# A change to a kernel

A Trainium2 kernel in raw Bass. Each change is traced through the code before it is run; then its result is given, and at the end why.

## The inputs

From the reference program:

~~~python
D_MODEL = 1024
BATCH = 1
SEQ = 512
DEPTH = 2
D_MIX = D_MODEL
W_CONV = D_MIX // 4
W_GLA = D_MIX // 4
W_MLA = D_MIX // 4
W_CFM = D_MIX // 4
SC_WIDTH = 3
GLA_HEADS = 4
GLA_DV = W_GLA // GLA_HEADS
GLA_DK = GLA_DV // 2
GLA_LOWRANK = 16
GLA_TAU = 16.0
GLA_CHUNK = 64
MLA_HEADS = 4
MLA_V_DIM = W_MLA // MLA_HEADS
MLA_NOPE = 64
MLA_ROPE = 32
MLA_Q_RANK = 256
MLA_KV_RANK = 128
ROPE_BASE = 10000.0
Q_BLOCK = 128
CFM_WIDTH = 31
D_FF = 2816
FFN_CONV_WIDTH = 3
DN_ALPHA = (2.0 * DEPTH) ** 0.25
DN_BETA = (8.0 * DEPTH) ** -0.25
EPS = 1e-5
SPLIT_SIZES = (
    W_CONV, W_CONV, W_CONV,
    GLA_HEADS * GLA_DK, GLA_HEADS * GLA_DK, W_GLA, W_GLA,
    GLA_LOWRANK, GLA_LOWRANK,
    MLA_Q_RANK, MLA_KV_RANK, MLA_ROPE,
    2 * W_CFM,
)
D_IN = sum(SPLIT_SIZES)
CHUNK = 64
N_MEM = 256
ROPE_THETA = 10000.0
LN_EPS = 1e-5
POOL_GROUPS = 4
POOL_GROUP_DIM = 128
POOL_WINDOWS = (2, 4, 8, 16)
POOL_WIDTH = POOL_GROUPS * POOL_GROUP_DIM
ATT_HEADS = 8
ATT_HEAD_DIM = 64
def setup_inputs(seed=0):
    out = dict(first_inputs(seed))
    for name, value in second_inputs(seed + 1).items():
        if name != "x":
            out[name + "_2"] = value
    return out
def setup_inputs(seed=0):
    import zlib
    import numpy as np
    out = dict(_drawn_inputs(seed))
    spreads = {}
    factors = {'b_gla_a': 5.862,
     'g_gla_head': 10.802,
     'g_mla_q': 5.06,
     'g_cfm_ln': 16.157,
     'b_cfm_ln': 11.242,
     'b_in_2': 6.198,
     'pool_scale_2': 8.989}
    for name, (base, spread) in spreads.items():
        noise = np.random.default_rng([zlib.crc32(name.encode()), seed]).standard_normal(out[name].shape)
        drawn = base * np.exp(spread * noise) if base else spread * noise
        out[name] = __import__('jax').numpy.asarray(drawn.astype(out[name].dtype))
    for name, factor in factors.items():
        out[name] = (out[name] * factor).astype(out[name].dtype)
    return out
~~~

## The kernel

This version passes the check below. Parts that the changes do not touch are left out, as marked.

~~~python
from contextlib import ExitStack
import concourse.bass as bass
from concourse import mybir
P = 128
S = 512
NT = S // P
D = 1024
KC = D // P
L = 2
F32 = mybir.dt.float32
F32R = mybir.dt.float32r
I32 = mybir.dt.int32
# ... lines 13 to 16 left out
ADD, SUB, MUL, MAX, MIN = ALU.add, ALU.subtract, ALU.mult, ALU.max, ALU.min
# ... lines 18 to 22 left out
D_FF = 2816
FC = D_FF // P
# ... lines 25 to 27 left out
MH, NOPE, ROPE, MD = 4, 64, 32, 96
R0 = NOPE
MLA_SCALE = MD ** -0.5
NE, NG = 16, 4
# ... lines 32 to 37 stand in the diff
N_KONST = K_TURN + 4 * P
N_ANGLES = 96
# ... lines 40 to 57 left out
    for k, (first, half) in enumerate(((0, 16), (16, 16), (32, 32), (64, 32))):
# ... lines 59 to 216 left out
    def __init__(self, name, sem, step=1):
        self.name, self.sem, self.step = name, sem, step
        self.counts = COUNTS.get(name, (0, 0, 0))
        self.paced = sum(TURNS[n].get(name, 0) for n in PACED)
        self.first = (0, self.counts[0], self.counts[0] + L * self.counts[1])
    def at(self, lane, k):
        layer_is = self.counts[lane.block]
        if lane.block == 2 and self.paced:
            layer_is -= self.paced * TURN_MAX
            k = lane.past * self.paced + k
        return lane.layer * (layer_is * self.step) + (self.first[lane.block] + k) * self.step
    def up(self, lane):
        lane.raised[self] = lane.raised.get(self, 0) + 1
        return self.step
    def last(self, lane, back=0):
        k = lane.raised[self] - back
        if lane.turn is not None:
            k = lane.turn[1] * TURNS.get(lane.turn[0], {}).get(self.name, 0) + k
        return self.at(lane, k)
class Lane:
    def __init__(self, eng, began):
        self.eng, self.began = eng, began
        self.enter(0, 0)
    def enter(self, block, layer):
        self.block, self.layer, self.raised, self.turn = block, layer, {}, None
# ... lines 242 to 246 left out
        self.turn, self.begun = (name, reg), dict(self.raised)
    def loop_end(self, count):
        name, _ = self.turn
# ... lines 250 to 254 left out
        self.turn = None
# ... lines 256 to 258 left out
    def alone(self, value):
        value = self.eng.to_reg(value) if self.block else value
        self.eng.wait_ge(self.began, 1)
        return value
class Stream:
    PER = (0, 96, 92)
    def __init__(self, sb, sem):
        self.raw = [sb(f"unit_raw{i}", [P, 1024], F32) for i in range(RAW)]
        self.hi = [sb(f"unit_hi{i}", [P, 1024], F32R) for i in range(SPLIT)]
        self.lo = [sb(f"unit_lo{i}", [P, 1024], F32R) for i in range(SPLIT)]
        self.loaded = [sem(f"unit_loaded{i}") for i in range(RAW)]
        self.hi_made = sem("unit_hi_made")
# ... lines 271 to 276 stand in the diff
        if pool is not None:
# ... lines 278 to 284 stand in the diff
        sp.eng.wait_ge(self.split, sp.alone(self.number(sp, j, turn, size) + 1))
        for dst, src in parts:
            sp.eng.dma_start(dst, src).then_inc(self.loaded[j % RAW], 16)
# ... lines 288 to 309 stand in the diff
        return self.hi[j % SPLIT], self.lo[j % SPLIT]
    def hi_is(self, pe, j, turn=0, size=RAW):
        return self.number(pe, j, turn, size) + 1
# ... lines 313 to 319 stand in the diff
             for w, e in ((0, s), (2, s - 1), (1, s)) if 0 <= e < NE
             for k in range(4)]
    AT = {unit: n for n, unit in enumerate(UNITS)}
    def __init__(self, sem, raw, hi, lo):
        self.raw, self.hi, self.lo = raw, hi, lo
        self.loaded = [sem(f"feed_loaded{i}") for i in range(self.RAW // 2)]
        self.hi_made, self.split, self.done = sem("feed_hi_made"), sem("feed_split"), sem("feed_done")
    def number(self, lane, n):
        return lane.layer * len(self.UNITS) + n
    def prime(self, pool, pe):
        if pool is not None:
            for _ in range(self.RAW):
                pool.nop().then_inc(self.split, 1)
        if pe is not None:
            for _ in range(self.SPLIT):
                pe.nop().then_inc(self.done, 1)
    def load(self, sp, n, src):
# ... lines 337 to 339 left out
        sp.eng.wait_ge(self.split, sp.alone(self.number(sp, n) + 1))
        sp.eng.dma_start(dst, src).then_inc(self.loaded[n % self.RAW // 2], 16)
    def high(self, act, n):
        laps = act.layer * (len(self.UNITS) // self.RAW) + n // self.RAW + 1
        act.eng.wait_ge(self.loaded[n % self.RAW // 2], laps * 32)
        act.eng.wait_ge(self.done, self.number(act, n) + 1)
        act.eng.activation(self.hi[n % self.SPLIT], self.raw[n % self.RAW], ACT.Copy).then_inc(self.hi_made, 1)
    def low(self, dve, n):
        dve.eng.wait_ge(self.hi_made, self.number(dve, n) + 1)
        dve.eng.tensor_tensor(self.lo[n % self.SPLIT], self.raw[n % self.RAW],
                              self.hi[n % self.SPLIT].bitcast(F32), SUB).then_inc(self.split, 1)
    def hi_is(self, lane, n):
        return self.number(lane, n) + 1
    def split_is(self, lane, n):
        return self.number(lane, n) + 1 + self.RAW
# ... lines 355 to 357 left out
    pe.matmul(out, wh, xh, start=first, stop=False)
    pe.matmul(out, wh, xl, start=False, stop=False)
def triple(pe, out, wh, wl, xh, xl, first, last):
    pe.matmul(out, wh, xh, start=first, stop=False)
    pe.matmul(out, wh, xl, start=False, stop=False)
    return pe.matmul(out, wl, xh, start=False, stop=last)
def flat(ap):
    return ap.rearrange("p a b -> p (a b)")
def over(ap, shape):
    return ap.broadcast_to(shape)
def build(nc, t, out):
    ctx = ExitStack()
    with ctx:
        def sb(name, shape, dt=F32, to=ctx):
            return to.enter_context(nc.sbuf_tensor(name, shape, dt))
        def sem(name):
            return ctx.enter_context(nc.semaphore(name))
# ... lines 375 to 378 left out
        xT_hi = sb("xT_hi", [P, KC, S], F32R)
        xT_lo = sb("xT_lo", [P, KC, S], F32R)
        ring = Stream(sb, sem)
        konst = sb("konst", [P, K_END])
        gb = sb("gb", [P, 2, D])
# ... lines 384 to 391 left out
        mv = sb("mv", [P, NT, 2])
        sd = sb("sd", [P, NT])
        rs = sb("rs", [P, NT])
        pcol = sb("pcol", [P, 224])
        gaup = sb("gaup", [32, 2, P])
        eps, unit1 = small[:, 0:1], small[:, 1:2]
        ident = konst[:, K_ID:K_ID + P]
        bank = [ctx.enter_context(nc.psum_tensor(f"bank{i}", [P, S], F32)) for i in range(8)]
# ... lines 400 to 405 stand in the diff
        scp = s1("scp", [P, 2, S + 2])
# ... lines 407 to 414 left out
        over_c = ExitStack()
        pm = [sb(f"pm{i}", [P, S], F32, over_c) for i in range(2)]
        pT = [sb(f"pT{i}", [P, NT, P], F32, over_c) for i in range(2)]
        og2 = sb("og2", [P, NT, W], F32, over_c)
        over_c.close()
        c_hi, c_lo = s1("c_hi", [P, 3, S], F32R), s1("c_lo", [P, 3, S], F32R)
# ... lines 421 to 432 stand in the diff
        qh = gb[:, :, :].rearrange("p a (b n) -> p (a b) n", n=S)
        kdT = proj[:, 6:8, :].rearrange("p a (c n) -> p (a c) n", n=P)
        ya = [proj[:, 1, :], proj[:, 4, :]]
        spare = flat(glu[:])[:, 0:NT * W]
        ffn = ExitStack()
        s4 = lambda name, shape, dt=F32: sb(name, shape, dt, ffn)
        g_hi, g_lo = s4("g_hi", [P, FC, S], F32R), s4("g_lo", [P, FC, S], F32R)
# ... lines 440 to 442 left out
        v_step, a_step = signal("v_step"), signal("a_step")
        set_up = signal("set_up")
        tab_arg, tab_sin, tab_mm, tab_ev = signal("tab_arg"), signal("tab_sin"), signal("tab_mm"), signal("tab_ev")
        gb_ld = signal("gb_ld", 16)
        norm_var, norm_sd, norm_z = signal("norm_var"), signal("norm_sd"), signal("norm_z")
# ... lines 448 to 467 left out
        up_ev, up_cv, up_act, up_val, up_hi, up_lo = (signal(n) for n in (
# ... lines 469 to 471 left out
        block = ctx.enter_context(nc.Block())
        def norm_v(V, n, last_unit, summed=None):
            def sums(i):
                if summed:
                    summed(i)
                if last_unit is None:
                    return
                if i < NT - 1:
                    V.eng.wait_ge(tile_sum.sem, tile_sum.at(V, (NT - 1) * n + i + 1))
                else:
                    V.eng.wait_ge(ring.done, ring.products(V, last_unit))
                for x in range(2):
                    c = slice(x * S, x * S + S)
                    V.eng.scalar_tensor_tensor(h[:, i, c], h[:, i, c], ALPHA, bank[2 * i + x][:], MUL, ADD).then_inc(v_step.sem, v_step.up(V))
            def moments(i):
                for x in range(2):
                    V.eng.bn_stats(stats[:, i, x, :], h[:, i, x * S:x * S + S]).then_inc(v_step.sem, v_step.up(V))
            def variance(i):
                V.eng.wait_ge(v_step.sem, V.alone(v_step.last(V)))
                V.eng.bn_aggr(mv[:, i, :], flat(stats[:, i, :, :])).then_inc(norm_var.sem, norm_var.up(V))
            def low(i):
                for x in range(2):
                    V.eng.wait_ge(norm_hi.sem, norm_hi.at(V, 2 * (NT * n + i) + x + 1))
# ... lines 495 to 509 stand in the diff
                if i + 1 < NT:
                    V.eng.wait_ge(v_step.sem, v_step.last(V, 1))
                    moments(i + 1)
# ... lines 513 to 515 left out
                V.eng.scalar_tensor_tensor(h[:, i, :], h[:, i, :], rs[:, i:i + 1], gb[:, 1, :], MUL, ADD).then_inc(norm_z.sem, norm_z.up(V))
# ... lines 517 to 520 left out
            low(NT - 1)
        def norm_a(A, n):
            def deviation(i):
                A.eng.wait_ge(norm_var.sem, norm_var.at(A, NT * n + i + 1))
                A.eng.activation(sd[:, i:i + 1], mv[:, i, 1:2], ACT.Sqrt, bias=eps).then_inc(norm_sd.sem, norm_sd.up(A))
            def high(i):
                for x in range(2):
# ... lines 528 to 538 stand in the diff
                T.eng.wait_ge(norm_z.sem, norm_z.at(T, NT * n + i + 1))
                for x in range(2):
# ... lines 541 to 544 left out
        def load_gb(A, g_row, b_row):
            A.eng.dma_start(gb[:, 0, :], over(g_row, [P, D])).then_inc(gb_ld.sem, gb_ld.up(A))
            A.eng.dma_start(gb[:, 1, :], over(b_row, [P, D])).then_inc(gb_ld.sem, gb_ld.up(A))
        def row(name, layer):
            return t[name][bass.ds(layer, 1), :]
        def chunk(T, units, j, out_bank, cols=slice(0, P), turn=0, size=RAW, kc=KC, n=S, src=None):
            wh, wl = (w[j % SPLIT][:, 0:kc * P].rearrange("p (k c) -> p k c", c=P) for w in (units.hi, units.lo))
            xh, xl = src or ([xT_hi[:, k, :] for k in range(kc)], [xT_lo[:, k, :] for k in range(kc)])
            T.eng.wait_ge(units.hi_made, units.hi_is(T, j, turn, size))
            for k in range(kc):
                two_of_three(T.eng, out_bank[:, 0:n], wh[:, k, :], xh[k], xl[k], k == 0)
            T.eng.wait_ge(units.split, units.split_is(T, j, turn, size))
            for k in range(kc):
                last = T.eng.matmul(out_bank[:, 0:n], wl[:, k, :], xh[k], start=False, stop=k == kc - 1)
            last.then_inc(units.done, 1)
# ... lines 560 to 564 left out
        U_UQ, U_UKV, U_GV, U_OUT, U_UP, U_DOWN = 6, 8, 10, 22, 30, 74
        U_OF = [0, 1, 2, 3, 4, 5, 7, 9] + list(range(14, 22))
        CHUNK_BANK = [k % 2 for k in range(6)] + [0, 1] + [(k + 1) % 2 for k in range(8, 14)] + [0, 0]
        WIDTH1 = {U_UQ: 768, U_UKV: 512}
        GV_BANK = (0, 5, 6, 7)
        HEAD_BANK = (2, 3, 6, 7)
        OUT_ORDER = (2, 3, 4, 5, 6, 7, 0, 1)
# ... lines 572 to 574 left out
        BEGUN = [("gv", j, 4) for j in range(4)] + [("chunk", k, 6) for k in range(8, 14)] + [("mean", 0, 1), ("chunk", 14, 6), ("var", 0, 1), ("chunk", 15, 6)]
        TAPS0 = 8
# ... lines 577 to 582 stand in the diff
            return ring.raw[j % RAW][:, :].rearrange("p (k c) -> p k c", c=P)
        def loads1(E):
# ... lines 585 to 588 left out
            for j in range(U_OUT):
# ... lines 590 to 608 left out
            with E.eng.Fori(0, FC // 2) as i:
                for s in range(4):
                    dst, j = cols3(U_UP + s), i * 2 + s // 2 + FC * (s % 2)
                    ring.load(E, U_UP + s, [(dst[:, x:x + 4, :], up[:, x:x + 4, bass.ds(j * P, P)]) for x in (0, 4)], turn=i)
            rows_unit(E, U_DOWN, FC, t["w_ffn_down"], l)
        def rows_unit(E, first, count, w, l, order=None):
            w = w[bass.ds(l, 1)].rearrange("o (k p) n -> (o p) k n", p=P)
            for k in range(count):
                dst = ring.raw[(first + k) % RAW]
# ... lines 618 to 628 stand in the diff
            for j in range(U_DOWN + SPLIT, U_DOWN + FC):
                ring.low(G, j)
# ... lines 631 to 640 stand in the diff
                    if hi:
                        T.eng.matmul(o, x_hi[:, row, c], wh[:, n], start=k == 0, stop=False)
                        T.eng.matmul(o, x_lo[:, row, c], wh[:, n], start=False, stop=False)
                    if lo:
                        last = T.eng.matmul(o, x_hi[:, row, c], wl[:, n], start=False, stop=k == count - 1)
                return last if lo else None
            if late:
                for k in range(SPLIT):
                    ready(k)
                    T.eng.wait_ge(ring.split, ring.split_is(T, first + k))
                    for i in range(2, NT):
                        passes(k, i, True, True)
                late()
                for k in range(SPLIT):
# ... lines 655 to 661 stand in the diff
                    ready(k)
                T.eng.wait_ge(ring.hi_made, ring.hi_is(T, first + k))
                for i in range(NT):
                    passes(k, i, True, False)
                T.eng.wait_ge(ring.split, ring.split_is(T, first + k))
# ... lines 667 to 690 stand in the diff
                last = T.eng.matmul(bank[b][:], mean_of[:], sq[:, i, :], start=i == 0, stop=i == n - 1)
            last.then_inc(rms_mm.sem, rms_mm.up(T))
# ... lines 693 to 698 left out
        def tensor1(T):
            pe = T.eng
            T.eng.wait_ge(norm_lo.sem, norm_lo.at(T, 0))
            def projected(k):
                o, j = bank[CHUNK_BANK[k]][:], U_OF[k]
                wh, wl = (w[j % SPLIT][:].rearrange("p (k c) -> p k c", c=P) for w in (ring.hi, ring.lo))
# ... lines 705 to 712 left out
                T.eng.wait_ge(ring.hi_made, ring.hi_is(T, j))
# ... lines 714 to 717 left out
                T.eng.wait_ge(ring.split, ring.split_is(T, j))
# ... lines 719 to 724 left out
            def values(j):
                wh, wl = ring.weights(T, U_GV + j)
# ... lines 727 to 802 left out
            wh, wl = ring.weights(T, U_UQ)
            wh, wl = (w[:, 0:768].rearrange("p (k n) -> p k n", k=2) for w in (wh, wl))
# ... lines 805 to 822 left out
            wh, wl = ring.weights(T, U_UKV)
# ... lines 824 to 827 left out
            wh, wl = (w[:, 0:S].rearrange("p (h n) -> p h n", h=MH)[:, :, NOPE:P] for w in (wh, wl))
# ... lines 829 to 877 left out
            def rows_ready(k):
                s, count = ((tok_lo, 2), (tok_lo, 4), (y_lo, 2), (y_lo, 4))[k // 2]
                T.eng.wait_ge(s.sem, s.at(T, count))
                if k == 0:
                    T.eng.wait_ge(m_or.sem, m_or.at(T, 4))
                    T.eng.wait_ge(g_oev.sem, g_oev.at(T, 8))
# ... lines 884 to 890 stand in the diff
                for s in range(4):
                    if s == 2:
# ... lines 893 to 899 stand in the diff
            for i, src in enumerate(srcs):
                A.eng.activation(sq[:, i, :], src, ACT.Square).then_inc(rms_sq.sem, rms_sq.up(A))
        def rstd_a(A, r, b, scale=1.0):
# ... lines 903 to 908 left out
        def gain_a(A, first, dst, src):
            for i in range(2):
                A.eng.wait_ge(y_val.sem, y_val.at(A, first + i + 1))
                A.eng.activation(xT_hi[:, dst + i, :], src[i], ACT.Copy, scale=col(G_BR + dst + i)).then_inc(y_hi.sem, y_hi.up(A))
# ... lines 913 to 915 left out
        def tok_hi_a(A, n, dst):
            for x in range(2):
                A.eng.wait_ge(tok_tr.sem, tok_tr.at(A, 2 * n + x + 1))
                A.eng.activation(xT_hi[:, dst + x, :], bank[2 + x][:], ACT.Copy, scale=col(G_BR + dst + x)).then_inc(tok_hi.sem, tok_hi.up(A))
        def scalar1(A):
# ... lines 921 to 1007 left out
            for n in range(17):
                if n:
# ... lines 1010 to 1012 left out
                    act.activation(flat(pT[(n - 1) % 2][:]), bank[B_TR][:], ACT.Copy).then_inc(at_te.sem, at_te.up(A))
# ... lines 1014 to 1020 left out
                for what, k, _ in BEGUN[ended:begun_by(pieces)]:
                    if what == "chunk":
                        evicted(k)
                    elif what == "gv":
                        unit_done(U_GV + k)
                        if k == 3:
                            for i in range(NT):
                                act.activation(gvgg[:, i, 0:W], bank[GV_BANK[i]][:, 0:W], ACT.Copy).then_inc(gv_ev.sem, gv_ev.up(A))
# ... lines 1029 to 1031 left out
            rstd_a(A, 2, 1)
            for what, k, _ in BEGUN[ended:]:
# ... lines 1034 to 1039 stand in the diff
            A.eng.wait_ge(a_step.sem, a_step.last(A))
            squares_a(A, [u[:, i, :] for i in range(2)])
# ... lines 1042 to 1047 left out
            squares_a(A, ya)
            rstd_a(A, 4, 0)
# ... lines 1050 to 1058 stand in the diff
                    q, x = s // 2, s % 2
                    ring.high(A, U_UP + SPLIT + s, turn=i)
                    act.activation(cv[x][:], bank[s][:], ACT.Copy, scale=tap_of(i, s, 1)).then_inc(up_ev.sem, up_ev.up(A))
                    if x:
# ... lines 1063 to 1065 left out
                        act.activation(g_hi[:, bass.ds(i * 2 + q, 1), :], bank[2 * q][:].unsqueeze(1), ACT.Copy).then_inc(up_hi.sem, up_hi.up(A))
# ... lines 1067 to 1070 left out
        def tap_of(i, s, tap):
            first = W_UP + 22 * (s % 2) + s // 2 + tap * 44
            return flat(pcol[:, first:].rearrange("p (n a) -> p n a", a=1)[:, bass.ds(i * 2, 1), :])
        def gain_v(V, first, dst, src):
            for i in range(2):
                V.eng.wait_ge(y_hi.sem, y_hi.at(V, first + i + 1))
                V.eng.scalar_tensor_tensor(xT_lo[:, dst + i, :], src[i], col(G_BR + dst + i),
                                                  xT_hi[:, dst + i, :].bitcast(F32), MUL, SUB).then_inc(y_lo.sem, y_lo.up(V))
        def tok_ms_v(V, w, src):
            V.eng.tensor_tensor(spare, flat(src[:]), flat(src[:]), MUL).then_inc(v_step.sem, v_step.up(V))
# ... lines 1081 to 1083 left out
        def tok_y_v(V, k, src):
            V.eng.wait_ge(tok_sd.sem, tok_sd.at(V, k))
            V.eng.reciprocal(gst[:, 32:36], gst[:, 16:20]).then_inc(v_step.sem, v_step.up(V))
# ... lines 1087 to 1094 left out
        def vector1(V):
# ... lines 1096 to 1143 left out
            turn = u[R0:MD, 1, :]
# ... lines 1145 to 1313 left out
        U2_IW, U2_V, U2_MK, U2_PW, U2_MV, U2_G, U2_OUT, U2_R = 5, 14, 26, 30, 31, 35, 83, 91
# ... lines 1315 to 1327 left out
        b_hi, b_lo = s5("b_hi", [P, 12, S], F32R), s5("b_lo", [P, 4, S], F32R)
# ... lines 1329 to 1331 left out
        d_lo = s5("d_lo", [P, 4, S], F32R)
        ranked = s5("ranked", [P, 4 * S])
        up = s5("up", [P, 4, S])
# ... lines 1335 to 1337 left out
        bm_lo = s5("bm_lo", [P, 4, S], F32R)
# ... lines 1339 to 1351 left out
        late = ExitStack()
# ... lines 1353 to 1401 left out
        gt_sig, gt_use, mg_hi, mg_lo, rt_sc, rt_oh, rt_rank, rt_dest, be_ok, rt_tr, slot_oh, slot_mm = (signal(n) for n in (
            "gt_sig", "gt_use", "mg_hi", "mg_lo", "rt_sc", "rt_oh", "rt_rank", "rt_dest", "be_ok", "rt_tr", "slot_oh", "slot_mm"))
        x_tr, x_hi, x_lo, act_h, h_val, h_tr, h_hi, h_lo, y_ev, yg_use = (signal(n) for n in (
            "x_tr", "x_hi", "x_lo", "act_h", "h_val", "h_tr", "h_hi", "h_lo", "y_ev", "yg_use"))
        ov_begin, ov_products, ov_read, ov_val = (signal(n) for n in ("ov_begin", "ov_products", "ov_read", "ov_val"))
        ov_wt, ov_x, ov_st = (signal(n, 16) for n in ("ov_wt", "ov_x", "ov_st"))
        h_st, rb_ld = (signal(n, 16) for n in ("h_st", "rb_ld"))
# ... lines 1409 to 1414 stand in the diff
            def wide(j, c):
                dst = cols3(j)
                ring.load(E, j, [(dst[:, x:x + 4, :], w[:, x:x + 4, c:c + P]) for x in (0, 4)])
            def pairs(j0, src, c0):
                for j in range(4):
                    dst = ring.raw[(j0 + j) % RAW][:, :].rearrange("p (k n) -> p k n", k=2)
# ... lines 1421 to 1464 left out
            E.eng.wait_ge(be_ok.sem, E.alone(be_ok.at(E, 1)))
# ... lines 1466 to 1468 left out
            with sp.Fori(0, NOV) as bb:
                E.loop("sp_moe", bb)
                with E.eng.If(bb < E.turns):
                    e = sp.value_load(bei[0:1, bass.ds(bb, 1)], min_val=0, max_val=NE - 1)
                    le = sp.snap(l * NE + e)
                    E.eng.wait_ge(feed.split, E.alone(feed.split_is(E, len(Feed.UNITS) - 1)))
                    E.eng.wait_ge(ov_begin.sem, E.alone(ov_begin.at(E, bb * 2)))
# ... lines 1476 to 1484 left out
        def splits2(G):
            g = G.eng
            widths = {U2_IW: 64, U2_PW: S}
            for j in range(U2_G):
                ring.part(G, j, width=widths.get(j, 1024))
# ... lines 1490 to 1496 stand in the diff
            G.eng.wait_ge(y_zero.sem, G.alone(y_zero.at(G, 0)))
            def gather(e):
                if e >= 2:
                    G.eng.wait_ge(x_tr.sem, G.alone(x_tr.at(G, 2 * (e - 1))))
                if e:
                    G.eng.wait_ge(xb_ld.sem, G.alone(xb_ld.at(G, e)))
# ... lines 1503 to 1505 left out
            def store(e):
                G.eng.wait_ge(y_ev.sem, G.alone(y_ev.at(G, 2 * e + 2)))
                if e:
                    G.eng.wait_ge(y_st.sem, G.alone(y_st.at(G, e)))
# ... lines 1510 to 1518 left out
            G.eng.wait_ge(y_st.sem, G.alone(y_st.at(G, NE)))
            G.eng.wait_ge(be_ok.sem, G.alone(be_ok.at(G, 1)))
# ... lines 1521 to 1547 left out
        def tensor2(T):
# ... lines 1549 to 1579 left out
            for c in range(ROPED):
# ... lines 1581 to 1585 left out
                if c == 4:
                    wh, wl = (w[:, 0:64].rearrange("p (k c) -> p k c", k=KC) for w in ring.weights(T, U2_IW))
# ... lines 1588 to 1602 left out
            for j in range(4):
                wh, wl = ring.weights(T, U2_V + j)
# ... lines 1605 to 1624 left out
            wh, wl = (w[:, 0:S].rearrange("p (g e) -> p g e", g=4) for w in ring.weights(T, U2_PW))
# ... lines 1626 to 1630 left out
            for j in range(4):
                wh, wl = ring.weights(T, U2_MV + j)
# ... lines 1633 to 1651 left out
            def passes(j, kc, ah, al, o):
                wh, wl = (w[j % SPLIT][:, 0:kc * P].rearrange("p (k c) -> p k c", c=P) for w in (ring.hi, ring.lo))
                T.eng.wait_ge(ring.hi_made, ring.hi_is(T, j))
                for k in range(kc):
                    two_of_three(pe, o, wh[:, k, :], ah[k], al[k], k == 0)
                    if k % 2:
                        yield
                T.eng.wait_ge(ring.split, ring.split_is(T, j))
                for k in range(kc):
                    last = pe.matmul(o, wl[:, k, :], ah[k], start=False, stop=k == kc - 1)
                    if k == kc - 1:
                        last.then_inc(ring.done, 1)
                    if k % 4 == 3:
                        yield
# ... lines 1666 to 1710 left out
            for s in range(NT * AH + 5):
# ... lines 1712 to 1735 left out
                if s >= 5 and (s - 5) % AH == AH - 1:
                    i = (s - 5) // AH
                    T.eng.wait_ge(a_or.sem, a_or.at(T, i + 1))
                    for c in range(4):
                        last = pe.transpose(bank[6 + i % 2][:, c * P:c * P + P], otok[:, c * P:c * P + P], ident)
# ... lines 1741 to 1747 stand in the diff
            for k in range(KC):
                last = triple(pe, bank[0][0:NE, :], wh[:, k, :], wl[:, k, :], xT_hi[:, k, :], xT_lo[:, k, :], k == 0, k == 7)
            last.then_inc(ring.done, 1)
            T.eng.wait_ge(rt_sc.sem, T.alone(rt_sc.at(T, 1)))
# ... lines 1752 to 1756 left out
            pe.matmul(bank[1][:, NT * NE:2 * NT * NE], ones[:], flat(oh[:, 2, :, :]), start=True, stop=True).then_inc(rt_rank.sem, rt_rank.up(T))
# ... lines 1758 to 1775 left out
            def up_unit(w, e, k):
                n = Feed.AT[w, e, k]
                wh, wl = (b[n % Feed.SPLIT].rearrange("p (k n) -> p k n", k=2) for b in (feed.hi, feed.lo))
# ... lines 1779 to 1787 left out
            def down_unit(e, k):
                n = Feed.AT[2, e, k]
                wh, wl = feed.hi[n % Feed.SPLIT], feed.lo[n % Feed.SPLIT]
# ... lines 1791 to 1826 left out
            with pe.Fori(0, NOV) as bb:
                T.loop("t_moe", bb)
                with T.eng.If(bb < T.turns):
                    T.eng.wait_ge(ov_x.sem, ov_x.at(T, bb + 1))
                    _, last = rows_turned(xb[0])
# ... lines 1832 to 1854 left out
        def scalar2(A):
# ... lines 1856 to 1936 left out
            for i in range(NT):
                pieces += M_PIECES[18 + i]
                A.eng.wait_ge(tok_tr.sem, tok_tr.at(A, i + 1))
                act.activation(b_hi[:, 8:12, i * P:i * P + P], bank[6 + i % 2][:].rearrange("p (c n) -> p c n", c=4), ACT.Copy).then_inc(tok_hi.sem, tok_hi.up(A))
                sigmoids(sigmoids_by(pieces))
            for s in range(NT * AH + 3):
# ... lines 1943 to 1949 left out
                if 0 < s <= NT * AH:
# ... lines 1951 to 1955 left out
                    act.activation(flat(apT[k % 2])[:, 0:nk], bank[4 + k % 2][:, 0:nk], ACT.Copy).then_inc(at_te.sem, at_te.up(A))
                if s >= 3 and (s - 3) % AH == AH - 1:
                    i = (s - 3) // AH
                    A.eng.wait_ge(a_ot.sem, a_ot.at(A, i + 1))
# ... lines 1960 to 1968 stand in the diff
            act.dma_start(row128[:], t["konst"][:, K_END:K_END + P]).then_inc(rb_ld.sem, rb_ld.up(A))
            A.eng.wait_ge(ring.done, ring.products(A, U2_R))
            act.activation(scT[:], bank[0][0:NE, :], ACT.Sigmoid).then_inc(rt_sc.sem, rt_sc.up(A))
            def x_high(e):
                for y in range(2):
                    A.eng.wait_ge(x_tr.sem, x_tr.at(A, 2 * e + y + 1))
                    act.activation(xbT_hi[e % 2][:, 4 * y:4 * y + 4, :], bank[y][:].rearrange("p (k t) -> p k t", k=4), ACT.Copy).then_inc(x_hi.sem, x_hi.up(A))
            def hidden_high(e):
                A.eng.wait_ge(h_tr.sem, h_tr.at(A, e + 1))
                act.activation(flat(hT_hi[:]), bank[4][:], ACT.Copy).then_inc(h_hi.sem, h_hi.up(A))
# ... lines 1979 to 1981 left out
            for n in range(Feed.SPLIT, len(Feed.UNITS) + Feed.SPLIT):
# ... lines 1983 to 1987 left out
                if (w, k) == (0, 3):
                    A.eng.wait_ge(feed.done, feed.products(A, n - Feed.SPLIT))
# ... lines 1990 to 2016 left out
        def vector2(V):
# ... lines 2018 to 2239 left out
            number = konst[:, K_BNO:K_BNO + NE]
# ... lines 2241 to 2437 left out
        def _(sp):
# ... lines 2439 to 2442 left out
        def _(pool):
            program(Lane(pool, began), "gpsimd")
        @block.tensor
        def _(pe):
            program(Lane(pe, began), "tensor")
        @block.scalar
        def _(act):
            program(Lane(act, began), "scalar")
        @block.vector
        def _(dve):
# ... lines 2453 to 2474 left out
~~~

## The check

Each version is built for the chip and then run in the instruction-level simulator with its race detector on. The run must end, and the outputs must be finite and agree with the reference within bounds. A version can fail by a data race, a semaphore race, a deadlock, NaN or inf, wrong values, a read of memory that it has not written, or a refusal by the build. The simulator fills memory that was never written with NaN and refuses most reads of bytes that still belong to an earlier tile.

## Change 1, to the kernel above

~~~diff
--- before.py
+++ after.py
@@ -32,6 +32,7 @@
 NOV = 2 * S // P
 NB = NOV + NE
 RAW, SPLIT = 4, 2
+HELD = 6
 K_ID, K_SWA, K_SWB, K_TRF, K_TRB, K_HEAD, K_BLK, K_FREQ, K_CNT, K_REV, K_TOK, K_BNO, K_END = (
     0, 128, 256, 384, 512, 640, 644, 900, 904, 968, 984, 1000, 1026)
 K_TURN = K_END + P
@@ -271,6 +272,24 @@
         self.split = sem("unit_split")
         self.done = sem("unit_done")
         self.base = (0, 0, L * self.PER[1])
+        self.homes, self.early = {}, {}
+    def hold(self, block, first, after, buffers):
+        count = len(buffers) // 2
+        for q in range(count):
+            self.homes[block, first + q] = buffers[2 * q], buffers[2 * q + 1]
+            self.early[block, first + q] = first + q - SPLIT - after[q]
+        if first + count < self.PER[block]:
+            following = [(block, first + count), (block, first + count + 1)]
+        else:
+            following = [(1, 0), (1, 1), (2, 0), (2, 1)]
+        for unit in following:
+            self.early[unit] = count
+    def pair(self, block, j, turn=0):
+        slot = self.hi[j % SPLIT], self.lo[j % SPLIT]
+        return self.homes.get((block, j), slot) if isinstance(turn, int) and turn == 0 else slot
+    def free(self, lane, j, turn=0, size=RAW):
+        early = self.early.get((lane.block, j), 0) if isinstance(turn, int) and turn == 0 else 0
+        return self.number(lane, j, turn, size) + 1 + HELD - early
     def number(self, lane, j, turn=0, size=RAW):
         return lane.layer * self.PER[lane.block] + turn * size + (self.base[lane.block] + j)
     def prime(self, pool, pe):
@@ -278,7 +297,7 @@
             for _ in range(RAW):
                 pool.nop().then_inc(self.split, 1)
         if pe is not None:
-            for _ in range(SPLIT):
+            for _ in range(SPLIT + HELD):
                 pe.nop().then_inc(self.done, 1)
     def load(self, sp, j, parts, turn=0, size=RAW):
         assert len(parts) == 2
@@ -288,22 +307,22 @@
     def part(self, pool, j, turn=0, size=RAW, width=1024):
         n = self.number(pool, j, turn, size)
         laps = pool.layer * (self.PER[pool.block] // RAW) + turn * (size // RAW) + (self.base[pool.block] + j) // RAW
-        raw, hi, lo = self.raw[j % RAW][:, 0:width], self.hi[j % SPLIT][:, 0:width], self.lo[j % SPLIT][:, 0:width]
+        raw, hi, lo = (b[:, 0:width] for b in (self.raw[j % RAW], *self.pair(pool.block, j, turn)))
         pool.eng.wait_ge(self.loaded[j % RAW], laps * 32 + 32)
-        pool.eng.wait_ge(self.done, pool.alone(n + 1))
+        pool.eng.wait_ge(self.done, pool.alone(self.free(pool, j, turn, size)))
         pool.eng.tensor_scalar(hi, raw, 1.0, 0.0, MUL, ADD).then_inc(self.hi_made, 1)
         pool.eng.wait_ge(self.hi_made, n + 1)
         pool.eng.tensor_tensor(lo, raw, hi.bitcast(F32), SUB).then_inc(self.split, 1)
     def high(self, act, j, turn=0, size=RAW, width=1024):
-        n = self.number(act, j, turn, size)
+        hi, _ = self.pair(act.block, j, turn)
         laps = act.layer * (self.PER[act.block] // RAW) + turn * (size // RAW) + (self.base[act.block] + j) // RAW
         act.eng.wait_ge(self.loaded[j % RAW], laps * 32 + 32)
-        act.eng.wait_ge(self.done, n + 1)
-        act.eng.activation(self.hi[j % SPLIT][:, 0:width], self.raw[j % RAW][:, 0:width], ACT.Copy).then_inc(self.hi_made, 1)
+        act.eng.wait_ge(self.done, self.free(act, j, turn, size))
+        act.eng.activation(hi[:, 0:width], self.raw[j % RAW][:, 0:width], ACT.Copy).then_inc(self.hi_made, 1)
     def low(self, pool, j, turn=0, size=RAW, width=1024):
         n = self.number(pool, j, turn, size)
         pool.eng.wait_ge(self.hi_made, n + 1)
-        raw, hi, lo = (b[:, 0:width] for b in (self.raw[j % RAW], self.hi[j % SPLIT], self.lo[j % SPLIT]))
+        raw, hi, lo = (b[:, 0:width] for b in (self.raw[j % RAW], *self.pair(pool.block, j, turn)))
         pool.eng.tensor_tensor(lo, raw, hi.bitcast(F32), SUB).then_inc(self.split, 1)
     def weights(self, pe, j, turn=0, size=RAW):
         pe.eng.wait_ge(self.split, self.split_is(pe, j, turn, size))
@@ -313,7 +332,7 @@
     def split_is(self, pe, j, turn=0, size=RAW):
         return self.number(pe, j, turn, size) + 1 + RAW
     def products(self, lane, j, turn=0, size=RAW):
-        return self.number(lane, j, turn, size) + 1 + SPLIT
+        return self.number(lane, j, turn, size) + 1 + SPLIT + HELD
 class Feed:
     RAW, SPLIT = 12, 4
     UNITS = [(w, e, k) for s in range(NE + 1)
@@ -400,6 +419,9 @@
         one = ExitStack()
         s1 = lambda name, shape, dt=F32: sb(name, shape, dt, one)
         proj = s1("proj", [P, 10, S])
+        over_k = ExitStack()
+        out_k = [sb(f"out_k{i}", [P, D], F32R, over_k) for i in range(2)]
+        over_k.close()
         kh = s1("kh", [P, 4, S])
         glu = s1("glu", [P, 2, S + 2 * HALO])
         u = s1("u", [P, 2, S])
@@ -421,12 +443,18 @@
         over_lax = ExitStack()
         qbd, sT = sb("qbd", [P, GH, P], F32, over_lax), sb("sT", [P, GH, P], F32, over_lax)
         over_lax.close()
+        over_gla = ExitStack()
+        out_gla = [sb(f"out_gla{i}", [P, D], F32R, over_gla) for i in range(5)]
+        over_gla.close()
         lax = s1("lax", [P, 2, S])
         eqk = s1("eqk", [P, 2, 2, S])
         qikd = s1("qikd", [P, 2, 2, S])
         gsm = s1("gsm", [P, 2, 3, NT])
         gse = s1("gse", [P, 2, 3, NT])
         state, stnew = s1("state", [P, W]), s1("stnew", [P, W])
+        over_v = ExitStack()
+        out_v = [sb("out_v", [P, D], F32R, over_v)]
+        over_v.close()
         vml = s1("vml", [P, NT, W])
         msum, mmx, mrs = s1("msum", [P, 16]), s1("mmx", [P, 16]), s1("mrs", [P, 16])
         one.close()
@@ -495,15 +523,36 @@
                     V.eng.tensor_tensor(
                         xT_lo[:, 4 * x:4 * x + 4, i * P:i * P + P], bank[2 * i + x][:].rearrange("p (k t) -> p k t", k=4),
                         xT_hi[:, 4 * x:4 * x + 4, i * P:i * P + P].bitcast(F32), SUB).then_inc(norm_lo.sem, norm_lo.up(V))
+            def finished(i):
+                V.eng.scalar_tensor_tensor(h[:, i, :], h[:, i, :], mv[:, i, 0:1], gb[:, 0, :], SUB, MUL).then_inc(v_step.sem, v_step.up(V))
+                V.eng.wait_ge(v_step.sem, v_step.last(V))
+                V.eng.scalar_tensor_tensor(h[:, i, :], h[:, i, :], rs[:, i:i + 1], gb[:, 1, :], MUL, ADD).then_inc(norm_z.sem, norm_z.up(V))
+            def inverse(i):
+                V.eng.wait_ge(norm_sd.sem, norm_sd.at(V, NT * n + i + 1))
+                V.eng.reciprocal(rs[:, i:i + 1], sd[:, i:i + 1]).then_inc(v_step.sem, v_step.up(V))
+            if last_unit is not None:
+                for i in range(NT):
+                    sums(i)
+                    V.eng.wait_ge(v_step.sem, v_step.last(V))
+                    moments(i)
+                    variance(i)
+                    if i == 0:
+                        V.eng.wait_ge(gb_ld.sem, gb_ld.at(V, 2 * n + 2))
+                    if i == NT - 1:
+                        low(0)
+                    inverse(i)
+                    finished(i)
+                for i in range(1, NT):
+                    low(i)
+                return
             sums(0)
-            if last_unit is not None or summed:
+            if summed:
                 V.eng.wait_ge(v_step.sem, v_step.last(V))
             moments(0)
             variance(0)
             V.eng.wait_ge(gb_ld.sem, gb_ld.at(V, 2 * n + 2))
             for i in range(NT):
-                V.eng.wait_ge(norm_sd.sem, norm_sd.at(V, NT * n + i + 1))
-                V.eng.reciprocal(rs[:, i:i + 1], sd[:, i:i + 1]).then_inc(v_step.sem, v_step.up(V))
+                inverse(i)
                 if i + 1 < NT:
                     sums(i + 1)
                 V.eng.scalar_tensor_tensor(h[:, i, :], h[:, i, :], mv[:, i, 0:1], gb[:, 0, :], SUB, MUL).then_inc(v_step.sem, v_step.up(V))
@@ -528,11 +577,11 @@
                     A.eng.wait_ge(norm_tr.sem, norm_tr.at(A, 2 * (NT * n + i) + x + 1))
                     A.eng.activation(xT_hi[:, 4 * x:4 * x + 4, i * P:i * P + P],
                                             bank[2 * i + x][:].rearrange("p (k t) -> p k t", k=4), ACT.Copy).then_inc(norm_hi.sem, norm_hi.up(A))
-            deviation(0)
-            deviation(1)
-            for i in range(NT):
-                if i + 2 < NT:
-                    deviation(i + 2)
+            for i in range(NT - 1):
+                deviation(i)
+            high(0)
+            deviation(NT - 1)
+            for i in range(1, NT):
                 high(i)
         def norm_pe(T, n):
             for i in range(NT):
@@ -577,6 +626,10 @@
         TAPS_AT = [4, 2, 4, 4, 4, 5, 0, 0, 7, 6, 6, 6, 6]
         GA, KR, CQ, CKV = SLOT[12], SLOT[12], SLOT[13], SLOT[15]
         Q_G, B_GA, G_Q, G_KV, W_CF, G_CF, B_CF, G_BR, W_UP = 0, 6, 8, 10, 11, 73, 75, 77, 85
+        OUT_HOMES = [x[:] for x in out_gla + out_k + out_v]
+        DOWN_HOMES = [flat(x[:, 2 * q:2 * q + 2, :]) for q in range(HELD) for x in (g_hi, g_lo)]
+        ring.hold(1, U_OUT + 4, [U_OUT - 1] * 3 + [U_OUT], OUT_HOMES)
+        ring.hold(1, U_DOWN + FC - HELD, [U_DOWN + 2 * HELD - 1] * HELD, DOWN_HOMES)
         def col(k):
             return pcol[:, k:k + 1]
         def cols3(j):
@@ -618,11 +671,10 @@
                 row = order[k] if order else k
                 ring.load(E, first + k, [(dst[:, x:x + S], w[:, row, x:x + S]) for x in (0, S)])
         def splits1(G):
-            for j in range(U_UP + SPLIT):
-                if SPLIT <= j < U_OUT:
-                    ring.low(G, j, width=WIDTH1.get(j, 1024))
-                else:
-                    ring.part(G, j)
+            for j in range(SPLIT):
+                ring.part(G, j)
+            for j in range(SPLIT, U_UP + SPLIT):
+                ring.low(G, j, width=WIDTH1.get(j, 1024))
             with G.eng.Fori(0, FC // 2) as i:
                 for s in range(4):
                     ring.low(G, U_UP + SPLIT + s, turn=i)
@@ -631,10 +683,10 @@
                 if j - U_DOWN - SPLIT < NB // L:
                     rows = bass.ds(G.layer * (NB // L * P) + (j - U_DOWN - SPLIT) * P, P)
                     G.eng.dma_start(y_dram[rows, :].rearrange("p (x c) -> p x c", c=P), over(zeros[:].unsqueeze(1), [P, KC, P])).then_inc(y_zero.sem, y_zero.up(G))
-        def rows_products(T, first, count, x_hi, x_lo, made=None, late=None, order=None, ready=None):
+        def rows_products(T, first, count, held, x_hi, x_lo, made=None, late=None, order=None, ready=None):
             def passes(k, i, hi, lo):
                 row = order[k] if order else k
-                wh, wl = ring.hi[(first + k) % SPLIT], ring.lo[(first + k) % SPLIT]
+                wh, wl = ring.pair(T.block, first + k)
                 c = slice(i * P, i * P + P)
                 for x in range(2):
                     n, o = slice(x * S, x * S + S), bank[2 * i + x][:]
@@ -655,7 +707,7 @@
                     for i in range(2):
                         last = passes(k, i, True, True)
                     last.then_inc(ring.done, 1)
-            for k in range(SPLIT if late else 0, count - 2):
+            for k in range(SPLIT if late else 0, count - held):
                 if made is not None:
                     T.eng.wait_ge(made.sem, made.at(T, k + 1))
                 if ready:
@@ -667,24 +719,19 @@
                 for i in range(NT):
                     last = passes(k, i, False, True)
                 last.then_inc(ring.done, 1)
-            if made is not None:
-                T.eng.wait_ge(made.sem, made.at(T, count))
-            if ready:
-                ready(count - 1)
-            T.eng.wait_ge(ring.split, ring.split_is(T, first + count - 2))
-            passes(count - 2, 0, True, True)
-            passes(count - 2, 1, True, True)
-            T.eng.wait_ge(ring.split, ring.split_is(T, first + count - 1))
             for i in range(NT):
-                last = passes(count - 1, i, True, True)
+                for k in range(count - held, count):
+                    if i == 0:
+                        if made is not None:
+                            T.eng.wait_ge(made.sem, made.at(T, k + 1))
+                        if ready:
+                            ready(k)
+                        T.eng.wait_ge(ring.split, ring.split_is(T, first + k))
+                    last = passes(k, i, True, True)
                 if i < NT - 1:
                     last.then_inc(tile_sum.sem, tile_sum.up(T))
                 else:
-                    last.then_inc(ring.done, 1)
-                if i + 2 < NT:
-                    last = passes(count - 2, i + 2, True, True)
-                    if i + 3 == NT:
-                        last.then_inc(ring.done, 1)
+                    last.then_inc(ring.done, held)
         def rms_t(T, r, first, n, b):
             for i in range(n):
                 T.eng.wait_ge(rms_sq.sem, rms_sq.at(T, first + i + 1))
@@ -884,7 +931,7 @@
             def banks_free():
                 T.eng.wait_ge(rms_rs.sem, rms_rs.at(T, 5))
                 T.eng.wait_ge(tok_lo.sem, tok_lo.at(T, 4))
-            rows_products(T, U_OUT, KC, xT_hi, xT_lo, late=banks_free, order=OUT_ORDER, ready=rows_ready)
+            rows_products(T, U_OUT, KC, len(OUT_HOMES) // 2, xT_hi, xT_lo, late=banks_free, order=OUT_ORDER, ready=rows_ready)
             norm_pe(T, 0)
             T.eng.wait_ge(norm_lo.sem, T.alone(norm_lo.at(T, 8)))
             with pe.Fori(0, FC // 2) as i:
@@ -893,7 +940,7 @@
                         T.eng.wait_ge(up_lo.sem, up_lo.at(T, i * 2))
                     chunk(T, ring, U_UP + s, bank[s], turn=i)
                 T.eng.wait_ge(up_lo.sem, up_lo.at(T, i * 2 + 1))
-            rows_products(T, U_DOWN, FC, g_hi, g_lo, late=lambda: T.eng.wait_ge(up_lo.sem, up_lo.at(T, FC)),
+            rows_products(T, U_DOWN, FC, len(DOWN_HOMES) // 2, g_hi, g_lo, late=lambda: T.eng.wait_ge(up_lo.sem, up_lo.at(T, FC)),
                           ready=lambda k: T.eng.wait_ge(up_lo.sem, up_lo.at(T, min(k + 1, FC))))
             norm_pe(T, 1)
         def squares_a(A, srcs):
@@ -1034,6 +1081,8 @@
                 if what == "chunk":
                     evicted(k)
             load_gb(A, t["ln1_g"][bass.ds(l, 1), :], t["ln1_b"][bass.ds(l, 1), :])
+            for j in range(U_OUT, U_OUT + SPLIT):
+                ring.high(A, j)
             for i in range(2):
                 A.eng.wait_ge(cfm_ln.sem, cfm_ln.at(A, i + 1))
                 act.activation(u[:, i, :], u[:, i, :], ACT.Silu, bias=col(B_CF + i)).then_inc(a_step.sem, a_step.up(A))
@@ -1050,9 +1099,10 @@
             tok_hi_a(A, 1, 4)
             gain_a(A, 0, 6, [u[:, i, :] for i in range(2)])
             gain_a(A, 2, 0, ya)
+            for j in range(U_OUT + SPLIT, U_UP + SPLIT):
+                ring.high(A, j)
             norm_a(A, 0)
             load_gb(A, t["ln2_g"][bass.ds(l, 1), :], t["ln2_b"][bass.ds(l, 1), :])
-            A.eng.wait_ge(ring.hi_made, A.alone(ring.hi_is(A, U_UP + 1)))
             with act.Fori(0, FC // 2) as i:
                 A.loop("a_up", i)
                 for s in range(4):
@@ -1409,6 +1459,8 @@
         PAR2 = 11
         xb_ld, y_st = signal("xb_ld", 16), signal("y_st", 16)
         ygl = [signal(f"yg_ld{i}", 16) for i in range(NT)]
+        OUT2_HOMES = [flat(x[:, c:c + 2, :]) for x, c in ((d_lo, 0), (d_lo, 2), (bm_lo, 0), (bm_lo, 2), (b_lo, 0), (b_lo, 2), (b_hi, 8), (b_hi, 10))]
+        ring.hold(2, U2_OUT + 4, [U2_OUT - 1] * 4, OUT2_HOMES)
         def loads2(E):
             l, sp = E.layer, E.eng
             w = t["w_in_2"][bass.ds(l, 1)].rearrange("o (k p) n -> (o p) k n", p=P)
@@ -1490,7 +1542,7 @@
             for j in range(U2_G, U2_OUT):
                 ring.part(G, j, width=1024 if (j - U2_G) % 2 == 0 else S)
             for j in range(U2_OUT, U2_R):
-                ring.part(G, j)
+                ring.low(G, j)
             ring.part(G, U2_R, width=P)
             G.eng.wait_ge(rt_dest.sem, G.alone(rt_dest.at(G, 1)))
             G.eng.wait_ge(h_st.sem, G.alone(h_st.at(G, 4)))
@@ -1741,7 +1793,7 @@
                     last.then_inc(a_ot.sem, a_ot.up(T))
             for _ in dense:
                 pass
-            rows_products(T, U2_OUT, KC, xT_hi, xT_lo, mg_lo)
+            rows_products(T, U2_OUT, KC, len(OUT2_HOMES) // 2, xT_hi, xT_lo, mg_lo)
             norm_pe(T, 0)
             T.eng.wait_ge(norm_lo.sem, norm_lo.at(T, 8))
             wh, wl = (w[:, 0:P].rearrange("p (k e) -> p k e", k=KC) for w in ring.weights(T, U2_R))
@@ -1960,9 +2012,14 @@
                     act.activation(b_hi[:, 4:8, i * P:i * P + P], bank[6 + i % 2][:].rearrange("p (c n) -> p c n", c=4), ACT.Copy).then_inc(a_oh.sem, a_oh.up(A))
             load_gb(A, t["ln1_g_2"][bass.ds(l, 1), :], t["ln1_b_2"][bass.ds(l, 1), :])
             sigmoids(len(GATED))
+            A.eng.wait_ge(ring.hi_made, A.alone(ring.hi_is(A, U2_OUT - 1)))
+            for j in range(U2_OUT, U2_OUT + SPLIT):
+                ring.high(A, j)
             for k in range(KC):
                 A.eng.wait_ge(gt_use.sem, gt_use.at(A, 24))
                 act.activation(xT_hi[:, k, :], merged[k], ACT.Copy).then_inc(mg_hi.sem, mg_hi.up(A))
+            for j in range(U2_OUT + SPLIT, U2_R):
+                ring.high(A, j)
             norm_a(A, 0)
             load_gb(A, t["ln2_g_2"][bass.ds(l, 1), :], t["ln2_b_2"][bass.ds(l, 1), :])
             act.dma_start(rbias[:], over(t["router_bias_2"].rearrange("(o n) -> o n", o=1), [P, NE])).then_inc(rb_ld.sem, rb_ld.up(A))
~~~

### Trace

1. Inventory, in diff order.
- `HELD = 6` is new.
- `Stream` gains `homes`, `early`, `hold`, `pair`, `free`. `prime` puts 8 on `unit_done`. `part`, `high`, `low` and `products` use the new thresholds and buffers.
- Overlays: `out_k` (2), `out_gla` (5), `out_v` (1), each [128,1024] F32R.
- `norm_v` gets a separate path when `last_unit` is given; `norm_a` is reordered.
- `OUT_HOMES`, `DOWN_HOMES` and two `ring.hold` calls for block 1.
- `splits1`: units 22..31 move their high half to ScalarE.
- `rows_products` runs `held` units tile by tile and raises `done` by `held`.
- `scalar1`: highs 22, 23 and 24..31 are added, and the `hi_made` wait is removed.
- Block 2: `OUT2_HOMES`, lows 83..90 on pool, highs on ScalarE.

2. Base arithmetic. Before: unit n waits `done >= n+1` with 2 primes, so unit n-2 is finished. Now it waits n+7 with 8 primes, again unit n-2. `products` is n+1+8, consistent with that.

3. Output homes, block 1. Units 26..29 have `after` 21,21,21,22, so `early` is 3,4,5,5. Unit 26 waits 26+7-3=30, which is unit 21's count 21+9. Unit 29 waits 31, unit 22's. Units 30 and 31 have `early` 4 and wait 33 and 34, the counts of units 24 and 25, the last users of slots 0 and 1. The held units' increment of 4 arrives once, on the last matmul, so counts below it stay exact.

4. Down homes. Units 90..95 have `early` 3..8, all waiting for unit 85, which is k=11. The homes are rows 0..11 of `g_hi` and `g_lo`; k=0..11 read those rows and k=12..21 read rows 12..21. Matmuls complete in program order by the Trainium skill's "TensorE: Matmul & The Clock Gate", so unit 85's increment means rows 0..11 have been read.

5. Wraparound. `(1,0)`, `(1,1)`, `(2,0)`, `(2,1)` get `early` 6. Layer 1 of block 1: number 96 waits for unit 88, the last user of slot 0, and 97 for 89. Right. Block 2's layer 0 follows the same tail. Block 2's layer 1 does not: there only four units are held, so `(2,0)` waits for local unit 84 while slot 0 is last read by 86, and `(2,1)` waits for 85 while slot 1 is last read by 91. Does the write overtake those reads?

6. Both writes are `ring.part(G, j)` on the pool. Before them, in the previous layer, the pool passed `x_tr` in `gather` and `y_ev` in `store`. TensorE raises `x_tr` after the router's `last.then_inc(ring.done, 1)`, so it has finished 86 and 91. The weak threshold is therefore covered.

7. Who makes `hi_made` in order? In block 1 the pool makes 0 and 1 and ScalarE makes 2..95. Pool's next part follows its own `low(95)`, which waits for all of them. Removing `A.eng.wait_ge(ring.hi_made, ...U_UP + 1...)` drops an order against the pool that is now ScalarE's own queue. In block 2, ScalarE waits `ring.hi_is(A, U2_OUT - 1)` before high 83; the pool reaches part 91 after `low(90)`. No two increments can swap.

8. Overlay sizes. `out_gla` is 5*4096=20480 bytes per partition; `lax`+`eqk`+`qikd` is 4096+8192+8192=20480. `out_k` is 8192, as is `kh`. `out_v` is 4096; `vml` with W=256 is 4*256*4=4096. The stacks close before those tensors, so nothing grows. Each home slice of `g_hi`, `d_lo` etc. is 2*512=1024 columns, F32R.

9. Are the old contents finished with at high 26? ScalarE has passed `gain_a`, which waits `y_val` 4, and high 24, which waits unit 22's products. TensorE issued those after `m_or` 4, `g_oev` 8 and `tok_lo` 4. Attention and GLA reads by TensorE lie before them in its queue. VectorE's remaining `gain_v` reads `u` and `ya` (`proj` slots 1 and 4), outside the homes. The pool writes the low halves only after `hi_made`. The GLA lines are left out, but the visible waits span them.

10. Reuse afterwards: the next writers of `kh`, `lax` or the FFN overlays follow the norm, which waits `ring.products(V, last_unit)`.

11. Can ScalarE block itself in block 1? High 22 and 23 need units 20 and 21; the `evicted` calls for chunks 14 and 15 already came first. High 24 needs unit 22, whose inputs `tok_lo`, `rms_rs` 5 come from ScalarE work issued earlier. Highs 30 and 31 need 24 and 25, which need `tok_lo` 4. Held units 26..29 need `y_lo` 4, from `y_hi` already issued. SP's load of unit 30 needs split 26, which the pool reaches first. No cycle.

12. Block 2: highs 83, 84 need 81, 82; the following `gt_use` 24 wait already depended on the gate products. Highs 85, 86 need units 83, 84, fed by `mg_lo` after ScalarE's eight copies. Highs 87..90 need only 82. Unit 91, with `early` 4, needs 85, the last user of slot 1.

13. Are `d_lo`, `bm_lo`, `b_lo` and `b_hi[8:12]` free? The dense products end before unit 82's increment. Where `merged` and the feed's buffers lie, and when the feed's loads start, is left out; this remains unconfirmed.

14. `rows_products`, held=4: i=0 waits split for k=4..7, then banks 0,1 receive k=4..7 and `tile_sum`; i=1, i=2 likewise; i=3 raises `done` by 4. `start` is k==0 and `stop` is k==7, so each bank's chain stays one group. Three `tile_sum` increments per call, as before. An increment of 4 or 6 on a matmul: the Trainium skill's overview states compute semaphores step by 1. Is it a build refusal? The page gives it among constraints without naming a check, and DMA increments use the same call with 16; a small doubt remains.

15. `norm_v`: sums(0), wait, moments, variance, inverse, finished; per tile 6 `v_step` increments, as before. `mv` is ordered by `norm_sd`, which follows `norm_var`; `rs` by the wait in `finished`. At i=3 `low(0)` comes after variance(3), and ScalarE runs `high(0)` then `deviation(3)`: high(0) needs TensorE's transposes after `norm_z` 1, already issued. `inverse(3)` then gets `norm_sd`.

16. `norm_a` before: deviations 0,1,2, high 0, deviation 3, highs 1..3. After: the same sequence, so the other norms are unaffected. `load_gb` follows high(3), hence `norm_z` 4, hence all `gb` reads.

17. Weighing: no fault follows from the printed lines. The riskiest access is ScalarE's write of units 87..90 into block 2's branch buffers, closed for the products by the wait on unit 82, with the feed's placement unseen. The wide `done` increment is the second doubt. The forecast is a pass.

Verdict before the run: it passes the check (chance of passing: 77 in 100).

### Result

The version passed the check. It also gave the right result on a Trainium2 chip.

## Why change 1 passed

A near version failed with a semaphore race:

~~~text
SemaphoreRace: Activation (I-13994) increments semaphore 104:unit_hi_made from 24 to 25 and is not ordered after Pool (I-3818)'s wait for it >= 24, which can be met by Pool (I-3814) (incremented it to 24) and also by this update: on hardware the wait may pass after either.
~~~

From that version to this one:

~~~diff
--- before.py
+++ after.py
@@ -672,9 +672,8 @@
                 ring.load(E, first + k, [(dst[:, x:x + S], w[:, row, x:x + S]) for x in (0, S)])
         def splits1(G):
-            for j in range(U_UP + SPLIT):
-                if SPLIT <= j < U_OUT or j >= U_OUT + 4:
-                    ring.low(G, j, width=WIDTH1.get(j, 1024))
-                else:
-                    ring.part(G, j)
+            for j in range(SPLIT):
+                ring.part(G, j)
+            for j in range(SPLIT, U_UP + SPLIT):
+                ring.low(G, j, width=WIDTH1.get(j, 1024))
             with G.eng.Fori(0, FC // 2) as i:
                 for s in range(4):
@@ -1083,4 +1082,6 @@
                     evicted(k)
             load_gb(A, t["ln1_g"][bass.ds(l, 1), :], t["ln1_b"][bass.ds(l, 1), :])
+            for j in range(U_OUT, U_OUT + SPLIT):
+                ring.high(A, j)
             for i in range(2):
                 A.eng.wait_ge(cfm_ln.sem, cfm_ln.at(A, i + 1))
@@ -1099,9 +1100,8 @@
             gain_a(A, 0, 6, [u[:, i, :] for i in range(2)])
             gain_a(A, 2, 0, ya)
-            for j in range(U_OUT + 4, U_UP + SPLIT):
+            for j in range(U_OUT + SPLIT, U_UP + SPLIT):
                 ring.high(A, j)
             norm_a(A, 0)
             load_gb(A, t["ln2_g"][bass.ds(l, 1), :], t["ln2_b"][bass.ds(l, 1), :])
-            A.eng.wait_ge(ring.hi_made, A.alone(ring.hi_is(A, U_UP + 1)))
             with act.Fori(0, FC // 2) as i:
                 A.loop("a_up", i)
@@ -2013,4 +2013,5 @@
             load_gb(A, t["ln1_g_2"][bass.ds(l, 1), :], t["ln1_b_2"][bass.ds(l, 1), :])
             sigmoids(len(GATED))
+            A.eng.wait_ge(ring.hi_made, A.alone(ring.hi_is(A, U2_OUT - 1)))
             for j in range(U2_OUT, U2_OUT + SPLIT):
                 ring.high(A, j)
~~~

The place most open to breakage is `unit_hi_made`. One counter is raised by two engines, and every low half waits on it as `self.number(...) + 1`. The rule comes from the message: an increment must be ordered after a wait that it could also meet, or after the increments that the wait counted.

The homes loosen the gate in front of unit 26. `free` for unit 26 is `done >= 26+7-3 = 30`, which asks only for unit 21's products.

In the near version Pool made units 22..25 with `ring.part`, while ScalarE made 26..31. ScalarE's high 26 also waits for its raw buffer. That load waits `split >= 27`, so unit 22's low half is done. No printed line ties it to Pool's unit 23, 24 or 25. The message fits: Activation raises 24 to 25 unordered with Pool's wait for 24. That wait is likely unit 23's low half, and the increment likely high 26.

This version has `for j in range(SPLIT): ring.part(G, j)` and makes 22..25 with `ring.high` on ScalarE. The highs from 22 on therefore come from one strict-FIFO queue in unit order. The dropped `hi_made` wait is then ScalarE's own earlier work.

In block 2 Pool makes units up to 82, so `A.eng.wait_ge(ring.hi_made, A.alone(ring.hi_is(A, U2_OUT - 1)))` separates the makers. Its absence alone was not run.

The trace in hindsight. The forecast was right. Step 7 decided it: ScalarE owns the run in block 1, and the added wait covers the handover in block 2. It did not spell out how early ScalarE could reach unit 26 under Pool ownership. Step 17 put the branch buffers first, while the near version broke on `unit_hi_made`. Step 1 is wrong on one point: `norm_a` is rewritten but not reordered, since its sequence of deviations and highs stays the same, as step 16 shows. Steps 9, 10 and 13 rest partly on left-out lines, as does step 7's "ScalarE makes 2..95" for units 2..21 and 76..95. The result settles step 14's doubt: the `held` increments of 4 and 6 build, pass the simulator and gave the right result on the chip, although the Trainium skill's overview says compute semaphores step by 1. Step 13's doubt is settled for this run only.

To carry over. When a change lets one engine run further ahead on a counter that two engines raise, check at each handover between makers that the new maker's first increment is ordered after every wait on that counter that it could also meet, or after the increments which that wait counted.
